# A change to a kernel

A Trainium2 kernel in raw Bass. Each change is traced through the code before it is run; then its result is given, and at the end why.

## The inputs

From the reference program:

~~~python
D_MODEL = 1024
BATCH = 1
SEQ = 1024
DEPTH = 2
DEC_BATCH = 1
DEC_SEQ = 32
PAST_LEN = 1024
CHUNK = 64
HEAD_DIM = 64
A_HEADS = 8
A_KV = 2
A_GROUP = A_HEADS // A_KV
IDX_HEADS = 4
IDX_DIM = 64
IDX_SCALE = (IDX_DIM ** -0.5) * (IDX_HEADS ** -0.5)
TOPK_MAX = 256
Q_BLOCK = 128
B_HEADS = 4
B_KV = 1
B_GROUP = B_HEADS // B_KV
WINDOW = 128
WIN_CHUNKS = WINDOW // CHUNK
M_HEADS = 4
N_MEM = 256
ROPE_THETA = 10000.0
EPS = 1e-6
A_W = A_HEADS * HEAD_DIM
B_W = B_HEADS * HEAD_DIM
M_W = M_HEADS * HEAD_DIM
MIX_W = A_W + B_W + M_W
IN_WIDTHS = (A_W, A_KV * HEAD_DIM, A_KV * HEAD_DIM, IDX_HEADS * IDX_DIM, IDX_DIM, IDX_HEADS,
             B_W, B_KV * HEAD_DIM, B_KV * HEAD_DIM, M_W, MIX_W)
IN_W = sum(IN_WIDTHS)
kernel_name = "hybrid_stream_dsa_swa_sink_mem_step"
_drawn_inputs = setup_inputs
def setup_inputs(seed: int = 0) -> dict:
    key = jax.random.key(seed)
    ks = jax.random.split(key, 18)
    f32 = jnp.float32
    nrm = lambda k, shape, scale: (jax.random.normal(k, shape, f32) * scale).astype(f32)
    return {
        "x_prompt": nrm(ks[0], (BATCH, SEQ, D_MODEL), 1.0),
        "x_sample": nrm(ks[1], (DEC_BATCH, DEC_SEQ, D_MODEL), 1.0),
        "mem_prompt": nrm(ks[2], (BATCH, N_MEM, D_MODEL), 1.0),
        "cache_a_k": nrm(ks[3], (DEPTH, DEC_BATCH, PAST_LEN, A_KV, HEAD_DIM), 1.0),
        "cache_a_v": nrm(ks[4], (DEPTH, DEC_BATCH, PAST_LEN, A_KV, HEAD_DIM), 1.0),
        "cache_idx_k": nrm(ks[5], (DEPTH, DEC_BATCH, PAST_LEN, IDX_DIM), 1.0),
        "cache_swa_k": nrm(ks[6], (DEPTH, DEC_BATCH, WINDOW, B_KV, HEAD_DIM), 1.0),
        "cache_swa_v": nrm(ks[7], (DEPTH, DEC_BATCH, WINDOW, B_KV, HEAD_DIM), 1.0),
        "cache_mem_k": nrm(ks[8], (DEPTH, DEC_BATCH, N_MEM, M_HEADS, HEAD_DIM), 1.0),
        "cache_mem_v": nrm(ks[9], (DEPTH, DEC_BATCH, N_MEM, M_HEADS, HEAD_DIM), 1.0),
        "g_norm": 1.0 + nrm(ks[10], (DEPTH, D_MODEL), 0.01),
        "w_in": nrm(ks[11], (DEPTH, D_MODEL, IN_W), D_MODEL ** -0.5),
        "sink": nrm(ks[12], (DEPTH, B_HEADS), 0.5),
        "g_mem": 1.0 + nrm(ks[13], (DEPTH, D_MODEL), 0.01),
        "w_mem_kv": nrm(ks[14], (DEPTH, D_MODEL, 2 * M_W), D_MODEL ** -0.5),
        "w_out": nrm(ks[15], (DEPTH, MIX_W, D_MODEL), MIX_W ** -0.5),
        "g_final": 1.0 + nrm(ks[16], (D_MODEL,), 0.01),
    }
def setup_inputs(seed=0):
    import zlib
    import numpy as np
    out = dict(_drawn_inputs(seed))
    spreads = {}
    factors = {'g_norm': 5.248, 'sink': 8.0, 'g_mem': 5.55, 'g_final': 5.716}
    for name, (base, spread) in spreads.items():
        noise = np.random.default_rng([zlib.crc32(name.encode()), seed]).standard_normal(out[name].shape)
        drawn = base * np.exp(spread * noise) if base else spread * noise
        out[name] = __import__('jax').numpy.asarray(drawn.astype(out[name].dtype))
    for name, factor in factors.items():
        out[name] = (out[name] * factor).astype(out[name].dtype)
    return out
~~~

## The kernel

This version passes the check below. Parts that the changes do not touch are left out, as marked.

~~~python
from contextlib import ExitStack
import concourse.bass as bass
from concourse import mybir
ALU = mybir.AluOpType
ACT = mybir.ActivationFunctionType
F32 = mybir.dt.float32
BF16 = mybir.dt.bfloat16
U32 = mybir.dt.uint32
I32 = mybir.dt.int32
AX_X = mybir.AxisListType.X
P = 128
D_MODEL = 1024
KD = D_MODEL // P
SEQ, DEC, PAST, N_MEM, DEPTH = 1024, 32, 1024, 256, 2
CHUNK, HD = 64, 64
NT = SEQ // P
SMP = NT
TILES = NT + 1
NTOK = SEQ + DEC
ROWS = [P] * NT + [DEC]
A_HEADS, A_KV, IDX_HEADS, B_HEADS, M_HEADS = 8, 2, 4, 4, 4
TOPK = min(256, SEQ // 4)
# ... lines 23 to 26 left out
NEG = -3.0e38
C_AQ, C_AK, C_AV, C_IQ, C_IK, C_IW, C_BQ, C_BK, C_BV, C_MQ, C_GATE, C_END = (
    0, 512, 640, 768, 1024, 1088, 1092, 1348, 1412, 1476, 1732, 2756)
R_IQ, R_AK, R_IK, R_BQ, R_BK, R_END = 0, 256, 384, 512, 768, 896
NKEYS = [P * (t + 1) for t in range(NT)] + [PAST + DEC]
KEY_OFF = [sum(NKEYS[:t]) for t in range(TILES + 1)]
SEARCHED = [t for t in range(TILES) if NKEYS[t] > TOPK]
NS = len(SEARCHED)
SLOT = [0, 2, 1, 3]
# ... lines 36 to 39 left out
THIRD = NTOK // 3
# ... lines 41 to 44 left out
def keys_of(item):
    t, kind, _ = item
    return NKEYS[t] if kind == "A" else N_MEM if kind == "M" else P if t == 0 else 2 * P if t < SMP else P + DEC
def groups_of(item):
    n = keys_of(item)
    blocks = [(b, min(P, n - b * P)) for b in range(-(-n // P))]
    at_once = P // ROWS[item[0]]
    if item[1] == "M":
        pairs = [(0, 1), (2, 3)] if at_once == 1 else [range(4)]
        return [[(h, b, w) for h in heads for b, w in blocks] for heads in pairs]
    whole = [blk for blk in blocks if blk[1] == P]
# ... lines 56 to 63 stand in the diff
    return -(-min(NKEYS[ITEMS[i][0]], 1024) // 512)
def ends_scores(i, j):
# ... lines 66 to 71 left out
def scores_by_batch(first, last):
    at, early = [[] for _ in range(last[len(ITEMS) - 1] + 1)], []
    for i in range(1, len(ITEMS)):
        units, before = score_steps(i), buffer_of(i)[1]
# ... lines 76 to 82 left out
def attention_steps():
    plan = batches()
    first, last = {}, {}
    for b, groups in enumerate(plan):
        for i, _ in groups:
            first.setdefault(i, b)
            last[i] = b
    early, scores = scores_by_batch(first, last)
# ... lines 91 to 106 left out
        done = t and (kind == "M" or ((kind, kv) == ("A", 1) and q == score_steps(q[1])[-1]))
# ... lines 108 to 118 left out
    steps, waiting, mixes = [("EXTRA",)] + early, [], []
    for b, groups in enumerate(plan):
# ... lines 121 to 130 left out
        steps += waiting
        waiting = [d for q in scores[b] for d in divisors(q)]
    steps += mixes + waiting + products(plan[-1])
    return steps + [s for t, c in ((NT - 1, 1), (SMP, 0)) for s in (("OUT", t, c), ("ADD", t, c))]
def scalar_order(steps):
    order, scores, last = [], [], None
    for s in steps:
# ... lines 138 to 144 stand in the diff
        last = s[0]
    return order + scores
def buffer_of(i):
# ... lines 148 to 157 stand in the diff
        steps += index[2:3]
# ... lines 159 to 168 stand in the diff
    for f in range(KD):
        if f == KD - 1:
            steps += [("QK", 0, 0)]
        steps.append(("GATE", f))
        if f == 0:
            steps.append(("QUERIES_T", SMP))
        steps += [("COUNT",)] * min(3 if f in (0, 3) else 2, SEARCH_STEPS - steps.count(("COUNT",)))
    assert steps.count(("COUNT",)) == SEARCH_STEPS
    return steps + attention_steps()
def kv_dmas(b, before):
    return sum(5 if t >= NT - 1 else 3 for t in range(b, before, 2))
# ... lines 180 to 192 left out
            a += 1
    return score, turn, att
# ... lines 195 to 203 stand in the diff
    return ROWS[n] if n < TILES else P
def turn_use(step, q=0):
    return TURN_USE[step + (("q", q),)]
def hybrid_stream_kernel(nc, x_prompt, x_sample, mem_prompt, cache_a_k, cache_a_v, cache_idx_k,
# ... lines 208 to 211 left out
    with ExitStack() as ctx:
        def sb(name, shape, dt=F32):
            return ctx.enter_context(nc.sbuf_tensor(name, shape, dt))
        first_sem = []
        def sem(name):
            s = ctx.enter_context(nc.semaphore(name))
            first_sem.append(s)
            return s
        score_ps = [ctx.enter_context(nc.psum_tensor(f"score_ps{b}", [P, 1024], F32)) for b in range(2)]
        turn_ps = [ctx.enter_context(nc.psum_tensor(f"turn_ps{b}", [P, 4, P], F32)) for b in range(2)]
        out_a_ps = ctx.enter_context(nc.psum_tensor("out_a_ps", [P, 4, P], F32))
        out_bm_ps = ctx.enter_context(nc.psum_tensor("out_bm_ps", [P, 4, P], F32))
# ... lines 224 to 229 stand in the diff
        sink_sb = sb("sink_sb", [P, B_HEADS])
        sumsq = sb("sumsq", [P, 16])
# ... lines 232 to 239 left out
        iqT = query_mem[:, 0:2 * NTOK].rearrange("p (j n) -> p j n", j=2)
        ikT = query_mem[:, 2 * NTOK:2 * NTOK + 2080]
# ... lines 242 to 252 left out
        bias = sb("bias", [P, KEY_OFF[TILES]])
        iw = sb("iw", [P, TILES, IDX_HEADS])
        iw_abs = sb("iw_abs", [P, TILES, IDX_HEADS])
        iw_sign = sb("iw_sign", [P, TILES, IDX_HEADS])
# ... lines 257 to 263 left out
        relu_sb = [work[:, 1056 * b:1056 * (b + 1)] for b in range(2)]
# ... lines 265 to 271 left out
        index_relu = [prob_bm[b][:, :] for b in range(2)]
        signs = [work[:, 3648 + 528 * c:4176 + 528 * c].bitcast(BF16) for c in range(len(BY_ACT))]
        cache_k_sb = work[:, 3648:4672].rearrange("p (b n) -> p b n", b=NT)
        cache_i_sb = work[:, 4672:5696].rearrange("p (b n) -> p b n", b=NT)
# ... lines 276 to 279 left out
        gate_w0 = work[:, 6720:7744].rearrange("p (k n) -> p k n", k=KD)
        extra_sb = sb("extra_sb", [DEC, 2, 4 * DEC])
# ... lines 282 to 288 stand in the diff
        found, bit, trial, flips, kept = (sb(n, [P, NS], U32) for n in ("found", "bit", "trial", "flips", "kept"))
        count, quota, margin, least, need = (sb(n, [P, NS]) for n in ("count", "quota", "margin", "least", "need"))
# ... lines 291 to 293 left out
        last_loaded = [sem(f"last_loaded{t}") for t in range(TILES)]
# ... lines 295 to 312 left out
        mem_stored = sem("mem_stored")
        rope_done = sem("rope_done")
# ... lines 315 to 321 stand in the diff
        gate_stored = [sem(f"gate_stored{b}") for b in range(2)]
        neg_top_done = sem("neg_top_done")
        prob_done = sem("prob_done")
        pv_done = sem("pv_done")
        inv_made = [sem(f"inv_made_{s}") for s in ("a", "bm")]
        divided = sem("divided")
        norm_written = [sem(f"norm_written_{s}") for s in ("a", "bm")]
        norm_loaded = [sem(f"norm_loaded_{s}") for s in ("a", "bm")]
        gate_scaled = [sem(f"gate_scaled_{s}") for s in ("a", "bm")]
# ... lines 331 to 334 left out
        dve_seq = sem("dve_seq")
        pool_seq = sem("pool_seq")
        layer_sems = list(first_sem)
        class Order:
            def __init__(self, eng, s):
                self.eng, self.sem, self.n = eng, s, 0
            def link(self, ins):
                self.n += 1
                ins.then_inc(self.sem, 1)
                self.eng.wait_ge(self.sem, self.n)
        def scores_made(eng, step):
            eng.wait_ge(score_full, SCORE_USE[step] + 1)
        def scores_taken(eng, step):
            u = SCORE_USE[step]
            eng.wait_ge(score_free[u % 2], u // 2 + 1)
        def turn_made(eng, step, q=0):
            eng.wait_ge(turn_full, turn_use(step, q) + 1)
        def turn_taken(eng, step, q=0):
# ... lines 353 to 363 stand in the diff
            b, is_a = buffer_of(i)[0], ITEMS[i][1] == "A"
            return (prob_a if is_a else prob_bm)[b], top[b + 2 * is_a], neg_top[b + 2 * is_a]
        def sum_cols(i, j):
# ... lines 367 to 369 left out
            return 8 + 4 * (j // 2) + j % 2 + (0 if kind == "B" else 2)
        def gate_banks(f):
            ps = score_ps[SCORE_USE[("GATE", f)] % 2]
# ... lines 373 to 383 left out
        def rope_rows(ops, eng, x, w, heads, r, t, seq, before, done):
            half = HD // 2
            def table(c0, c1):
                return rope_sb[0:r, t:t + 1, c0:c1].broadcast_to([r, heads, c1 - c0])
            if t:
                eng.wait_ge(done, t)
            ops.tensor_tensor(w[:, :, 0:half], x[:, :, half:HD], table(HD, HD + half), ALU.mult).then_inc(seq, 1)
            ops.tensor_tensor(w[:, :, half:HD], x[:, :, 0:half], table(HD + half, 2 * HD), ALU.mult
                              ).then_inc(seq, 1)
            eng.wait_ge(seq, before + 2)
            ops.tensor_tensor(x, x, table(0, HD), ALU.mult).then_inc(seq, 1)
            eng.wait_ge(seq, before + 3)
            ops.tensor_tensor(x, x, w, ALU.add).then_inc(done, 1)
        with nc.Block() as block:
            @block.sync
            def _(sp):
                sp.dma_start(rope_sb[:, 0:NT, :], rope_table[0:SEQ, :].rearrange("(t p) c -> p t c", p=P)
                             ).then_inc(rope_loaded, 16)
                sp.dma_start(rope_sb[0:DEC, SMP, :], rope_table[SEQ:NTOK, :]).then_inc(rope_loaded, 16)
                sp.wait_ge(rope_loaded, 32)
            @block.gpsimd
# ... lines 405 to 414 stand in the diff
                pool.wait_ge(start_made, 2)
                nc.gpsimd.affine_select(out=ident[:, :], in_=ident[:, :], compare_op=ALU.not_equal, fill=1.0,
                                        base=0, pattern=[[-1, P]], channel_multiplier=1).then_inc(start_made, 1)
                pool.wait_ge(start_made, 3)
                nc.gpsimd.memset(window_mask[0:CHUNK, 2 * P - CHUNK:], NEG).then_inc(start_made, 1)
                pool.wait_ge(start_made, 4)
                nc.gpsimd.memset(window_mask[CHUNK:P, 0:CHUNK], NEG).then_inc(start_made, 1)
                pool.wait_ge(start_made, 5)
        for layer in range(DEPTH):
            with nc.Block() as block:
                @block.sync
                def _(sp):
                    def w_cols(slot, c0, c1):
                        sp.dma_start(w_slot[slot][:, :, 0:c1 - c0],
                                     w_in[layer, :, c0:c1].rearrange("(k p) n -> p k n", p=P)
                                     ).then_inc(w_loaded[slot], 16)
# ... lines 431 to 521 left out
                    for f in range(KD):
                        scores_taken(sp, ("GATE", f))
                        for u in range(gate_stores(f)):
                            rows, block, half = slice(0, P), f, slice(0, P)
                            if f < 4:
                                rows = slice(HD * u, HD * (u + 1))
                                block, g = (2 * f + u) % 4, (2 * f + u) // 4
                                half = slice(HD * g, HD * (g + 1))
# ... lines 530 to 533 left out
                    def tile_load(t):
                        if t < 2:
                            for b in range(2):
                                sp.wait_ge(gate_stored[b], 16 * sum(gate_stores(f) for f in range(b, KD, 2)))
# ... lines 538 to 540 left out
                        for tile, rows in x_parts(t, layer):
                            sp.dma_start(tile, rows).then_inc(x_loaded[t % 2], 16)
                        sp.dma_start(gate_sb[t % 2][:, :, 0:ROWS[t]],
                                     gate_dram[:, :, t * P:t * P + ROWS[t]].rearrange("f p n -> p f n")
                                     ).then_inc(gate_loaded[t % 2], 16)
# ... lines 546 to 555 stand in the diff
                            src = rows[4 * u:4 * u + 4, :].rearrange("(a k) q -> a k q", a=1)
                            sp.dma_start(norm_sb[HD * u:HD * (u + 1), 4 * bm:4 * bm + 4, 0:r],
                                         src.broadcast_to([HD, 4, r])).then_inc(norm_loaded[bm], 16)
                    def x_store(t):
                        for c in range(2 if t < SMP else 1):
                            scores_taken(sp, ("OUT", t, c))
                        for tile, rows in x_parts(t):
                            sp.dma_start(rows, tile).then_inc(x_stored[t % 2], 16)
# ... lines 564 to 573 left out
                    for b in range(2):
                        sp.wait_ge(x_stored[b], 16 * sum(len(x_parts(t)) for t in range(b, TILES, 2)))
                        sp.wait_ge(kv_stored[b], 16 * kv_dmas(b, TILES))
                    sp.wait_ge(mem_stored, 16 * 6)
                @block.tensor
                def _(pe):
# ... lines 580 to 605 left out
                    for step in STEPS:
# ... lines 607 to 658 left out
                        elif kind == "GATE":
# ... lines 660 to 666 left out
                            at = P * (f % 4)
                            w = w_slot[f // 4][:, :, at:at + P] if f else gate_w0
                            for c, o in enumerate(gate_banks(f)):
                                for k in range(KD):
                                    last = nc.tensor.matmul(o, w[:, k, :], hT_v[:, k, THIRD * c:THIRD * (c + 1)],
                                                            start=(k == 0), stop=(k == KD - 1))
                            last.then_inc(score_full, 1)
                        elif kind == "KEYS_T":
                            t = step[1]
                            pe.wait_ge(rope_done, t + 1)
                            part = [raw[t % 2][0:ROWS[t], P * j:P * (j + 1)] for j in range(7)]
# ... lines 678 to 701 stand in the diff
                            pe.wait_ge(query_roped, t + 1)
                            part = [query_raw[t % 2][0:ROWS[t], P * j:P * (j + 1)] for j in range(6)]
                            turn(step, 0, part[0:4])
                            turn(step, 1, part[4:6])
                        elif kind == "EXTRA":
                            out = score_buffer(step)
                            for h in range(A_HEADS):
                                g, j = h // 4, h % 4
                                last = nc.tensor.matmul(out[0:DEC, 512 * g + DEC * j:512 * g + DEC * (j + 1)],
# ... lines 711 to 713 left out
                            last.then_inc(score_full, 1)
                        elif kind == "QK":
                            i, j = step[1:]
                            t, what, g = ITEMS[i]
# ... lines 718 to 722 left out
                            if what == "A":
                                c, head = 512 * (j % chunks_of(i)), 2 * g + j // chunks_of(i)
                                k0, w = (0 if t < SMP else SEQ) + c, min(512, NKEYS[t] - c)
# ... lines 726 to 804 left out
                def _(act):
                    def scores(step):
                        u = SCORE_USE[step]
                        act.wait_ge(score_full, u + 1)
                        return score_ps[u % 2], score_free[u % 2]
# ... lines 810 to 814 left out
                    for step in scalar_order(STEPS):
# ... lines 816 to 857 left out
                        elif kind == "KEYS":
# ... lines 859 to 861 left out
                            if t >= 2:
                                turn_made(act, ("KEYS_T", t - 2), 1)
                                act.wait_ge(kv_stored[b], 16 * kv_dmas(b, t))
                            second = 512 - C_IK
                            def put(dst, c0, c1):
                                if t == SMP:
                                    slot, at = (0, c0 - C_AK) if c1 <= C_IK else (1, c0 - C_IK)
# ... lines 869 to 886 left out
                            ins.then_inc(free, 1)
                        elif kind == "KEYS_T":
                            t = step[1]
                            r = ROWS[t]
                            bank, free = turned(step, 1)
                            nc.scalar.copy(bqT[:, :, t * P:t * P + r], bank[:, 0:2, 0:r])
# ... lines 893 to 917 stand in the diff
                            ps, free = scores(step)
                            if t >= 2:
                                turn_made(act, ("QUERIES_T", t - 2), 1)
                            src = ([ps[DEC * j:DEC * (j + 1), 0:256] for j in range(3)] if t == SMP else
                                   [ps[0:r, 256 * j:256 * (j + 1)] for j in range(3)])
# ... lines 923 to 926 left out
                            ins.then_inc(free, 1)
                        elif kind == "QUERIES_T":
                            t = step[1]
                            r = ROWS[t]
                            bank, free = turned(step, 0)
                            nc.scalar.copy(aqT[:, :, t * P:t * P + r], bank[:, :, 0:r]).then_inc(free, 1)
                            bank, free = turned(step, 1)
                            nc.scalar.copy(mqT[:, :, t * P:t * P + r], bank[:, 0:2, 0:r]).then_inc(free, 1)
                        elif kind == "GATE":
                            f = step[1]
                            _, free = scores(step)
                            if f >= 2:
                                act.wait_ge(gate_stored[f % 2], 16 * sum(gate_stores(e) for e in range(f % 2, f, 2)))
                            for c, o in enumerate(gate_banks(f)):
                                ins = nc.scalar.activation(gate_raw[f % 2][:, THIRD * c:THIRD * (c + 1)], o, ACT.Silu)
                            ins.then_inc(free, 1)
                        elif kind == "QK":
                            i, j = step[1:]
                            t, what, _ = ITEMS[i]
                            r = ROWS[t]
                            prob, _, neg_b = item_buffers(i)
                            if not ends_scores(i, j):
                                continue
                            act.wait_ge(neg_top_done, QK_DONE.index((i, j)) + 1)
                            if what == "A":
                                pair = j // chunks_of(i)
                                for u in range(A_KV):
                                    head, neg = 2 * u + pair, neg_b[0:r, 2 * pair + u:2 * pair + u + 1]
                                    p, col = prob[0:r, 1056 * head:1056 * head + NKEYS[t]], sum_cols(i, head)
                                    ins = nc.scalar.activation(p, p, ACT.Exp, bias=neg, scale=SM_SCALE,
                                                               accum_out=sums[t % 2][0:r, col:col + 1])
# ... lines 958 to 976 stand in the diff
                            w, n = group[0][2], r * len(group)
                            bank, free = turned(step)
                            if a >= 4:
                                act.wait_ge(pv_done, a - 3)
                            nc.scalar.copy(prob_t[a % 4][0:w, 0:n], bank.rearrange("p k n -> p (k n)")[0:w, 0:n]).then_inc(free, 1)
                @block.gpsimd
                def _(pool):
                    for step in STEPS:
                        kind = step[0]
                        if kind == "SQUARE":
# ... lines 987 to 989 left out
                            nc.gpsimd.tensor_scalar(meansq[0:r, n:n + 1], sumsq[0:r, n:n + 1], 1.0 / D_MODEL, EPS,
                                                    ALU.mult, ALU.add).then_inc(mean_done, 1)
# ... lines 992 to 1001 left out
                        elif kind == "GATE_SCALE":
# ... lines 1003 to 1005 left out
                            pool.wait_ge(norm_loaded[bm], 32 * t)
                            nc.gpsimd.tensor_tensor(gate_sb[t % 2][:, k, 0:r], gate_sb[t % 2][:, k, 0:r],
                                                    norm_sb[:, k, 0:r], ALU.mult).then_inc(gate_scaled[bm], 1)
                @block.vector
                def _(dve):
                    order = Order(dve, dve_seq)
                    link = order.link
                    def signal(ins, s, value):
                        ins.then_inc(s, 1)
                        dve.wait_ge(s, value)
                    def scores(step):
                        u = SCORE_USE[step]
                        dve.wait_ge(score_full, u + 1)
                        return score_ps[u % 2], score_free[u % 2]
# ... lines 1020 to 1099 left out
                    for step in STEPS:
                        kind = step[0]
                        if kind == "SQUARE":
# ... lines 1103 to 1105 left out
                            nc.vector.tensor_scalar(x_sb[n % 2][0:r, :], x_sb[n % 2][0:r, :], rstd[0:r, n:n + 1], None,
                                                    ALU.mult).then_inc(x_normed, 1)
                        elif kind == "NORM":
# ... lines 1109 to 1112 left out
                            for q in range(2):
# ... lines 1114 to 1117 left out
                                nc.vector.tensor_tensor(dst, bank[:, :, 0:r], g.broadcast_to([P, 4, r]), ALU.mult
                                                        ).then_inc(free, 1)
# ... lines 1120 to 1133 left out
                        elif kind == "KEYS_T":
                            t = step[1]
                            r = ROWS[t]
                            bank, free = turned(step, 0)
                            k0 = t * P if t < SMP else SEQ + PAST
                            nc.vector.tensor_copy(iqT[:, :, t * P:t * P + r], bank[:, 0:2, 0:r])
# ... lines 1140 to 1163 stand in the diff
                                    link(nc.vector.memset(s, 0.0))
                                    link(nc.vector.memset(s[0:CHUNK, NKEYS[t] - CHUNK:], NEG))
# ... lines 1166 to 1168 left out
                        elif kind == "QK":
                            i, j = step[1:]
                            t, what, g = ITEMS[i]
                            r = ROWS[t]
                            prob, top_b, neg_b = item_buffers(i)
                            ps, free = scores(step)
                            if j == 0 and buffer_of(i)[1] is not None:
                                probs_turned(dve, buffer_of(i)[1])
                            if what == "A":
                                pair, c = j // chunks_of(i), j % chunks_of(i)
                                n, k0, at, top_at = NKEYS[t], KEY_OFF[t], 512 * c, 2 * pair
                                w = min(512, n - at)
                                for u in range(A_KV):
                                    col, head = top_at + u, 1056 * (2 * u + pair)
# ... lines 1183 to 1190 left out
                                if n > 1024:
                                    at, c = 1024, 0
                                    for u in range(A_KV):
                                        col, head = top_at + u, 1056 * (2 * u + pair)
                                        ins = nc.vector.tensor_tensor_reduce(
                                            prob[0:r, head + at:head + n],
                                            extra_sb[:, u, DEC * (2 * g + pair):DEC * (2 * g + pair + 1)],
                                            bias[0:r, k0 + at:k0 + n], 1.0, top_b[0:r, 4 + col:5 + col],
                                            ALU.add, ALU.max, top_b[0:r, col:col + 1])
                                    link(ins)
                                nc.vector.tensor_scalar(neg_b[0:r, top_at:top_at + 2],
                                                        top_b[0:r, 4 * c + top_at:4 * c + top_at + 2], -SM_SCALE, None,
# ... lines 1203 to 1218 stand in the diff
                                                                    op0=ALU.mult, op1=ALU.max))
                                link(nc.vector.tensor_scalar(neg_b[0:r, :], top_b[0:r, 0:4], -1.0, None, ALU.mult))
                                nc.vector.tensor_tensor(sink_arg[t % 2][0:r, :], sink_sb[0:r, :], neg_b[0:r, :], ALU.add
                                                        ).then_inc(neg_top_done, 1)
                            else:
                                nc.vector.tensor_scalar(neg_b[0:r, :], top_b[0:r, 0:4], -SM_SCALE, None, ALU.mult
                                                        ).then_inc(neg_top_done, 1)
                        elif kind == "EXTRA":
                            ps, free = scores(step)
                            signal(nc.vector.tensor_copy(extra_sb[:, :, :], ps[0:DEC, :].rearrange(
                                "p (g n) -> p g n", g=2)[:, :, 0:4 * DEC]), free, SCORE_USE[step] // 2 + 1)
                        elif kind == "SCALE":
                            t, bm = step[1:]
                            r, b = ROWS[t], t % 2
                            for i in [ITEMS.index((t, k, 0)) for k in "BM"] if bm else [ITEMS.index((t, "A", 1))]:
                                probs_written(dve, i, len(score_steps(i)) - 1)
                            if bm:
                                both = sums[b][0:r, 8:16].rearrange("p (u k) -> p u k", u=2)[:, :, 0:2]
# ... lines 1237 to 1245 stand in the diff
                            r, prob = ROWS[t], item_buffers(i)[0]
                            probs_written(dve, i, len(score_steps(i)) - 1)
                            cols = [sum_cols(i, slot) for slot in range(4)]
                            if what == "B":
                                for u in range(2):
                                    at = slice(cols[2 * u], cols[2 * u] + 2)
                                    ins = nc.vector.tensor_tensor(sums[t][0:r, at], sums[t][0:r, at],
                                                                  sink_exp[t][0:r, 2 * u:2 * u + 2], ALU.add)
                                link(ins)
                            for u in range(2):
                                at = slice(cols[2 * u], cols[2 * u] + 2)
                                ins = nc.vector.reciprocal(inv_sum[t][0:r, at], sums[t][0:r, at])
                            link(ins)
                            for slot in range(4):
                                at = (1056 if what == "A" else 256) * slot
# ... lines 1261 to 1264 left out
                        elif kind == "PT" and copied_by_dve(ATT_GROUP[step[1:]]):
# ... lines 1266 to 1268 left out
                            bank, free = turned(step)
                            if a >= 4:
                                dve.wait_ge(pv_done, a - 3)
                            nc.vector.tensor_copy(prob_t[a % 4][0:w, 0:n], bank.rearrange("p k n -> p (k n)")[0:w, 0:n]).then_inc(free, 1)
# ... lines 1273 to 1357 left out
    half = HD // 2
# ... lines 1359 to 1363 left out
def kernel(**inputs):
# ... lines 1365 to 1370 left out
    for name in _INS:
        a = _np.ascontiguousarray(inputs[name])
        arrays[f"in_{name}_dram"] = a
        args.append(nc.dram_tensor(f"in_{name}_dram", a.shape, _mybir.dt.from_np(a.dtype), kind="ExternalInput").ap())
    table = rope_constants()
    arrays["rope_table_dram"] = table
    args.append(nc.dram_tensor("rope_table_dram", table.shape, F32, kind="ExternalInput").ap())
    args.append(nc.dram_tensor("x_scratch", (NTOK, D_MODEL), F32, kind="Internal").ap())
    args.append(nc.dram_tensor("gate_scratch", (KD, P, NTOK), F32, kind="Internal").ap())
    args.append(nc.dram_tensor("norm_scratch", (2, 2, 8, P), F32, kind="Internal").ap())
    for i, shape in enumerate(_OUTS):
        args.append(nc.dram_tensor(f"out_{i}_dram", shape, F32, kind="ExternalOutput").ap())
# ... lines 1383 to 1385 left out
~~~

## The check

Each version is built for the chip and then run in the instruction-level simulator with its race detector on. The run must end, and the outputs must be finite and agree with the reference within bounds. A version can fail by a data race, a semaphore race, a deadlock, NaN or inf, wrong values, a read of memory that it has not written, or a refusal by the build. The simulator fills memory that was never written with NaN and refuses most reads of bytes that still belong to an earlier tile. The race detector takes semaphore waits and drains, with what follows from them, as order. Queue order serves between TensorE's matmuls and transposes, except in the row-tile case below; on another engine it does not order a compute instruction's write after an earlier compute instruction's read, whatever the distance. It also counts as data races, when nothing orders them, two engines on one PSUM bank and 32-partition quadrant, reads included; two matmuls from different row tiles of one tiling mode into one bank and quadrant; and two Pool instructions in which different Q7 cores both read or both write the same 16 partitions, the cores being counted from each operand's start partition. A wait on an engine's compute instruction covers its earlier compute instructions. Most reads of SBUF or PSUM bytes last written under another tensor's name are refused, padding included.

## Change 1, to the kernel above

~~~diff
--- before.py
+++ after.py
@@ -56,8 +56,6 @@
     parts = [whole[k:k + at_once] for k in range(0, len(whole), at_once)] + [[blk] for blk in blocks if blk[1] < P]
     order = range(4) if item[1] == "A" else (0, 2, 1, 3)
     return [[(h, b, w) for b, w in part for h in order] for part in parts]
-def reads_scores(item):
-    return item[1] == "M" or (item[1] == "B" and item[0] == SMP)
 def score_steps(i):
     return [("QK", i, j) for j in range(2 * chunks_of(i) if ITEMS[i][1] == "A" else 1)]
 def chunks_of(i):
@@ -138,7 +136,7 @@
         if last == "PT" != s[0]:
             order += scores
             scores = []
-        if s[0] == "QK" and s[1] and not reads_scores(ITEMS[s[1]]):
+        if s[0] == "QK" and s[1]:
             scores.append(s)
         else:
             order.append(s)
@@ -148,10 +146,12 @@
     same = [n for n, it in enumerate(ITEMS) if (it[1] == "A") == (ITEMS[i][1] == "A")]
     at = same.index(i)
     return at % 2, same[at - 2] if at >= 2 else None
+def index_steps(t):
+    return [("INDEX", t, hp, c) for hp in range(IDX_HEADS // 2) for c in range(-(-NKEYS[t] // 512))]
 def plan():
     steps = [("SQUARE", 0), ("SQUARE", 1), ("NORM", 0), ("NORM", 1)]
     for t in range(TILES):
-        index = [("INDEX", t - 2, h) for h in range(IDX_HEADS) if t - 2 in SEARCHED]
+        index = index_steps(t - 2) if t - 2 in SEARCHED else []
         steps += [("SQUARE", t + 2), ("KEYS", t)] + index[0:1] + [("NORM", t + 2)] + index[1:2]
         if t:
             steps.append(("KEYS_T", t - 1))
@@ -159,10 +159,11 @@
         if t >= TILES - CACHE_GROUPS:
             steps.append(("CACHE", t - TILES + CACHE_GROUPS))
         steps += index[3:4] + [("ROPE", t)]
-    steps += [("INDEX", NT - 1, h) for h in range(IDX_HEADS)] + [("KEYS_T", SMP)]
+    steps += index_steps(NT - 1) + [("KEYS_T", SMP)]
+    last = index_steps(SMP)
     for h, filler in enumerate([("QUERIES", 0), ("MEM", 0), ("MEM", 1)]):
-        steps += [filler, ("INDEX", SMP, h)]
-    steps.append(("INDEX", SMP, IDX_HEADS - 1))
+        steps += [filler] + last[2 * h:2 * h + 2]
+    assert len(last) == 6
     steps += [("TOPK",), ("MEM_T", 0), ("MEM_T", 1)]
     for t in range(1, TILES):
         steps += [("QUERIES", t), ("QUERIES_T", t - 1)] + [("COUNT",)] * 2
@@ -195,9 +196,12 @@
 ITEMS = item_list()
 STEPS = plan()
 SCORE_USE, TURN_USE, ATT_GROUP = numbered(STEPS)
+INDEX_STEPS = [s for s in STEPS if s[0] == "INDEX"]
 QK_DONE = [s[1:] for s in STEPS if s[0] == "QK" and ends_scores(*s[1:])]
 def copied_by_dve(a):
     return a % 5 in (1, 3)
+def norm_writes(t):
+    return sum(-(-ROWS[n] // 32) for n in range(1, t + 1))
 def gate_stores(f):
     return 2 if f < 4 else 1
 def norm_rows(n):
@@ -224,6 +228,7 @@
         ident = sb("ident", [P, P])
         rope_sb = sb("rope_sb", [P, TILES, 128])
         window_mask = sb("window_mask", [P, 2 * P])
+        no_mask = sb("no_mask", [P, 2 * P])
         half_neg = sb("half_neg", [P, 16])
         one = sb("one", [P, 1])
         gamma = sb("gamma", [P, 2, KD])
@@ -282,7 +287,8 @@
         sums = [sb(f"sums{b}", [P, 16]) for b in range(2)]
         sink_exp = [sb(f"sink_exp{b}", [P, B_HEADS]) for b in range(2)]
         sink_arg = [sb(f"sink_arg{b}", [P, B_HEADS]) for b in range(2)]
-        inv_sum = [sb(f"inv_sum{b}", [P, 16]) for b in range(2)]
+        inv_sum = [sb(f"inv_sum{b}", [P, 32]) for b in range(2)]
+        inv_turned = [[sb(f"inv_turned{b}_{bm}", [P, 32]) for bm in range(2)] for b in range(2)]
         norm_sb = sb("norm_sb", [P, KD, P])
         top = [sb(f"top{b}", [P, 8]) for b in range(4)]
         neg_top = [sb(f"neg_top{b}", [P, 4]) for b in range(4)]
@@ -315,7 +321,6 @@
         kv_stored = [sem(f"kv_stored{b}") for b in range(2)]
         iw_done = sem("iw_done")
         score_added = sem("score_added")
-        extra_free = sem("extra_free")
         trial_ready = sem("trial_ready")
         act_counted = sem("act_counted")
         query_roped = sem("query_roped")
@@ -353,11 +358,7 @@
             g = turn_use(step, q)
             eng.wait_ge(turn_free[g % 2], g // 2 + 1)
         def probs_written(eng, i, j):
-            if reads_scores(ITEMS[i]):
-                scores_taken(eng, ("QK", i, j))
-            else:
-                before = QK_DONE[:QK_DONE.index((i, j)) + 1]
-                eng.wait_ge(prob_done, sum(not reads_scores(ITEMS[n]) for n, _ in before))
+            eng.wait_ge(prob_done, QK_DONE.index((i, j)) + 1)
         def probs_turned(eng, i):
             turn_made(eng, ("PT", i, len(groups_of(ITEMS[i])) - 1))
         def item_buffers(i):
@@ -405,10 +406,13 @@
             def _(pool):
                 nc.gpsimd.memset(ident[:, :], 0.0).then_inc(start_made, 1)
                 nc.gpsimd.memset(half_neg[:, :], -0.5)
+                nc.gpsimd.memset(no_mask[:, :], 0.0)
                 nc.gpsimd.memset(one[:, :], 1.0)
                 nc.gpsimd.memset(iw[:, :, :], 0.0)
                 nc.gpsimd.memset(sumsq[:, :], 1.0)
                 nc.gpsimd.memset(count[:, :], 0.0)
+                for b in range(2):
+                    nc.gpsimd.memset(inv_sum[b][:, :], 0.0)
                 for i, t in enumerate(SEARCHED):
                     nc.gpsimd.memset(quota[:, i:i + 1], float(2 * TOPK - NKEYS[t]) if t in BY_ACT else float(TOPK))
                 nc.gpsimd.memset(window_mask[:, :], 0.0).then_inc(start_made, 1)
@@ -546,10 +550,10 @@
                     def norm_turn(t, bm):
                         r, rows = ROWS[t], norm_dram[t % 2, bm, :, 0:ROWS[t]]
                         sp.wait_ge(inv_made[bm], t)
-                        with nc.allow_non_contiguous_dma("a head's sums lie one to a partition"):
-                            sp.dma_start(rows.rearrange("c q -> q c"), inv_sum[t % 2][0:r, 8 * bm:8 * bm + 8]
+                        for q in range(0, r, 32):
+                            sp.dma_start(rows[:, q:q + 32], inv_turned[t % 2][bm][q + 8 * bm:q + 8 * bm + 8, :]
                                          ).then_inc(norm_written[bm], 16)
-                        sp.wait_ge(norm_written[bm], 16 * t)
+                        sp.wait_ge(norm_written[bm], 16 * norm_writes(t))
                         if t >= 2:
                             sp.wait_ge(gate_scaled[bm], t - 1)
                         for u in range(2):
@@ -678,24 +682,19 @@
                             turn(step, 0, part[0:4])
                             turn(step, 1, part[4:7])
                         elif kind == "INDEX":
-                            t, h = step[1:]
-                            if h == 0:
+                            t, hp, c = step[1:]
+                            if (hp, c) == (0, 0):
                                 turn_taken(pe, ("KEYS_T", t), 0)
                                 if t == SMP:
                                     turn_taken(pe, ("KEYS_T", t), 1)
-                            r, half, k0 = ROWS[t], HD * (h % 2), 0 if t < SMP else SEQ
+                            r, k0 = ROWS[t], (0 if t < SMP else SEQ) + 512 * c
+                            w = min(512, NKEYS[t] - 512 * c)
                             out = score_buffer(step)
-                            q = iqT[half:half + HD, h // 2, t * P:t * P + r]
-                            for c in range(0, NKEYS[t], 512):
-                                w = min(512, NKEYS[t] - c)
-                                if c < 1024:
-                                    o = out[0:r, c:c + w]
-                                else:
-                                    if h:
-                                        pe.wait_ge(extra_free, h)
-                                    o = out_bm_ps[0:r, 0, 0:w]
-                                last = nc.tensor.matmul(o, q, ikT[half:half + HD, k0 + c:k0 + c + w],
-                                                        start=True, stop=True)
+                            for u in range(2):
+                                half = slice(HD * u, HD * (u + 1))
+                                last = nc.tensor.matmul(out[0:r, 512 * u:512 * u + w],
+                                                        iqT[half, hp, t * P:t * P + r],
+                                                        ikT[half, k0:k0 + w], start=True, stop=True)
                             last.then_inc(score_full, 1)
                         elif kind == "QUERIES_T":
                             t = step[1]
@@ -893,25 +892,17 @@
                             k0 = t * P if t < SMP else SEQ + P
                             nc.scalar.copy(bkT[:, k0:k0 + r], bank[:, 2, 0:r]).then_inc(free, 1)
                         elif kind == "INDEX":
-                            t, h = step[1:]
-                            r, n = ROWS[t], NKEYS[t]
-                            u = IDX_HEADS * SEARCHED.index(t) + h
+                            t, hp, c = step[1:]
+                            r, w, u = ROWS[t], min(512, NKEYS[t] - 512 * c), INDEX_STEPS.index(step)
                             ps, free = scores(step)
                             act.wait_ge(iw_done, t + 1)
-                            relu = (index_relu if t < SMP else relu_sb)[u % 2]
-                            if (t, h) == (SMP, 0):
-                                for b in range(2):
-                                    act.wait_ge(kv_stored[b], 16 * kv_dmas(b, TILES))
                             if u >= 2:
-                                act.wait_ge(score_added, u - 1)
-                            scale = iw_abs[0:r, t, h:h + 1]
-                            ins = nc.scalar.activation(relu[0:r, 0:min(n, 1024)], ps[0:r, 0:min(n, 1024)],
-                                                       ACT.Relu, scale=scale)
+                                act.wait_ge(score_added, 2 * (u - 1))
+                            for k in range(2):
+                                at = slice(512 * k, 512 * k + w)
+                                ins = nc.scalar.activation(index_relu[u % 2][0:r, at], ps[0:r, at], ACT.Relu,
+                                                           scale=iw_abs[0:r, t, 2 * hp + k:2 * hp + k + 1])
                             ins.then_inc(free, 1)
-                            if n > 1024:
-                                ins = nc.scalar.activation(relu[0:r, 1024:n], out_bm_ps[0:r, 0, 0:n - 1024],
-                                                           ACT.Relu, scale=scale)
-                                ins.then_inc(extra_free, 1)
                         elif kind == "QUERIES":
                             t = step[1]
                             r, b = ROWS[t], t % 2
@@ -958,19 +949,14 @@
                                 ins.then_inc(prob_done, 1)
                                 continue
                             w = keys_of(ITEMS[i])
-                            direct = reads_scores(ITEMS[i])
-                            if direct:
-                                ps, free = scores(step)
-                                if buffer_of(i)[1] is not None:
-                                    probs_turned(act, buffer_of(i)[1])
                             if what == "B":
                                 nc.scalar.activation(sink_exp[t % 2][0:r, :], sink_arg[t % 2][0:r, :], ACT.Exp)
                             for slot in range(4):
                                 at, col = slice(256 * slot, 256 * slot + w), sum_cols(i, slot)
-                                ins = nc.scalar.activation(prob[0:r, at], ps[0:r, at] if direct else prob[0:r, at],
+                                ins = nc.scalar.activation(prob[0:r, at], prob[0:r, at],
                                                            ACT.Exp, bias=neg_b[0:r, slot:slot + 1], scale=SM_SCALE,
                                                            accum_out=sums[t % 2][0:r, col:col + 1])
-                            ins.then_inc(free if direct else prob_done, 1)
+                            ins.then_inc(prob_done, 1)
                         elif kind == "PT" and not copied_by_dve(ATT_GROUP[step[1:]]):
                             a, r = ATT_GROUP[step[1:]], ROWS[ITEMS[step[1]][0]]
                             group = groups_of(ITEMS[step[1]])[step[2]]
@@ -1140,24 +1126,25 @@
                             nc.vector.tensor_copy(akT[:, k0:k0 + r], bank[:, 2, 0:r])
                             nc.vector.tensor_copy(ikT[:, k0:k0 + r], bank[:, 3, 0:r]).then_inc(free, 1)
                         elif kind == "INDEX":
-                            t, h = step[1:]
-                            r, n = ROWS[t], NKEYS[t]
-                            u = IDX_HEADS * SEARCHED.index(t) + h
-                            if n > 1024:
-                                dve.wait_ge(extra_free, h + 1)
-                            else:
-                                scores_taken(dve, step)
-                            s, rl = bias[0:r, KEY_OFF[t]:KEY_OFF[t] + n], (index_relu if t < SMP else relu_sb)[u % 2][0:r, 0:n]
-                            sign = iw_sign[0:r, t, h:h + 1]
-                            if h == 0:
-                                ins = nc.vector.tensor_scalar(s, rl, sign, None, ALU.mult)
-                            else:
-                                ins = nc.vector.scalar_tensor_tensor(out=s, in0=rl, scalar=sign, in1=s,
-                                                                     op0=ALU.mult, op1=ALU.add)
-                            signal(ins, score_added, u + 1)
-                            if h == IDX_HEADS - 1 and t < SMP:
-                                link(nc.vector.memset(s[0:CHUNK, n - CHUNK:n], NEG))
+                            t, hp, c = step[1:]
+                            r, n, u = ROWS[t], NKEYS[t], INDEX_STEPS.index(step)
+                            w = min(512, n - 512 * c)
+                            scores_taken(dve, step)
+                            s = bias[0:r, KEY_OFF[t] + 512 * c:KEY_OFF[t] + 512 * c + w]
+                            for k in range(2):
+                                rl = index_relu[u % 2][0:r, 512 * k:512 * k + w]
+                                sign = iw_sign[0:r, t, 2 * hp + k:2 * hp + k + 1]
+                                if (hp, k) == (0, 0):
+                                    ins = nc.vector.tensor_scalar(s, rl, sign, None, ALU.mult)
+                                else:
+                                    ins = nc.vector.scalar_tensor_tensor(out=s, in0=rl, scalar=sign, in1=s,
+                                                                         op0=ALU.mult, op1=ALU.add)
+                                signal(ins, score_added, 2 * u + k + 1)
+                            if hp == IDX_HEADS // 2 - 1 and 512 * c + w == n and t < SMP:
+                                link(nc.vector.memset(s[0:CHUNK, w - CHUNK:w], NEG))
                         elif kind == "TOPK":
+                            for b in range(2):
+                                dve.wait_ge(kv_stored[b], 16 * kv_dmas(b, TILES))
                             for t in range(TILES):
                                 if t not in SEARCHED:
                                     s = bias[:, KEY_OFF[t]:KEY_OFF[t + 1]]
@@ -1203,16 +1190,14 @@
                                                         ALU.mult).then_inc(neg_top_done, 1)
                                 continue
                             w = keys_of(ITEMS[i])
-                            if reads_scores(ITEMS[i]):
-                                s4 = ps[0:r, :].rearrange("p (h n) -> p h n", h=4)[:, :, 0:w]
-                                link(nc.vector.tensor_reduce(top_b[0:r, 0:4], s4, AX_X, ALU.max))
-                            else:
-                                for slot in range(4):
-                                    at = slice(256 * slot, 256 * slot + w)
-                                    ins = nc.vector.tensor_tensor_reduce(
-                                        prob[0:r, at], ps[0:r, at], window_mask[0:r, 2 * P - w:2 * P],
-                                        1.0, -3.4e38, ALU.add, ALU.max, top_b[0:r, slot:slot + 1])
-                                signal(ins, free, SCORE_USE[step] // 2 + 1)
+                            masked = what == "B" and t < SMP
+                            mask = window_mask[0:r, 2 * P - w:2 * P] if masked else no_mask[0:r, 0:w]
+                            for slot in range(4):
+                                at = slice(256 * slot, 256 * slot + w)
+                                ins = nc.vector.tensor_tensor_reduce(
+                                    prob[0:r, at], ps[0:r, at], mask, 1.0, -3.4e38, ALU.add, ALU.max,
+                                    top_b[0:r, slot:slot + 1])
+                            signal(ins, free, SCORE_USE[step] // 2 + 1)
                             if what == "B":
                                 link(nc.vector.scalar_tensor_tensor(out=top_b[0:r, 0:4], in0=top_b[0:r, 0:4],
                                                                     scalar=SM_SCALE, in1=sink_sb[0:r, :],
@@ -1237,9 +1222,10 @@
                                 link(nc.vector.tensor_tensor(both, both, sink_exp[b][0:r, :].rearrange(
                                     "p (u k) -> p u k", u=2), ALU.add))
                             if t >= 3:
-                                dve.wait_ge(norm_written[bm], 16 * (t - 2))
+                                dve.wait_ge(norm_written[bm], 16 * norm_writes(t - 2))
                             at = slice(8 * bm, 8 * bm + 8)
-                            nc.vector.reciprocal(inv_sum[b][0:r, at], sums[b][0:r, at]).then_inc(inv_made[bm], 1)
+                            link(nc.vector.reciprocal(inv_sum[b][0:r, at], sums[b][0:r, at]))
+                            nc.vector.transpose(inv_turned[b][bm][0:r, :], inv_sum[b][0:r, :]).then_inc(inv_made[bm], 1)
                         elif kind == "DIVIDE":
                             i = step[1]
                             t, what, _ = ITEMS[i]
~~~

### Trace

1. Hunks, in order.
- `reads_scores` is removed. `scalar_order` now defers every QK with `s[1]` nonzero.
- `index_steps(t)` makes INDEX steps (t, hp, c): two heads in one score buffer, 512 keys per step. `plan` is adapted, with `assert len(last) == 6`.
- `INDEX_STEPS` and `norm_writes` are new.
- New or wider SBUF: `no_mask` [P,256], `inv_sum` 16 to 32 columns, four `inv_turned` [P,32].
- `extra_free` is removed. `probs_written` uses only `prob_done`.
- Pool memsets `no_mask` and `inv_sum`.
- `norm_turn` stores 32-query pieces from `inv_turned`.
- PE, ACT and DVE INDEX are rewritten. The `kv_stored` wait moves from ACT to DVE's TOPK.
- M and SMP-B QK go through `prob` on DVE, then exp in place on ACT. SCALE adds a DVE transpose.

2. Step counts. SEARCHED is t = 2..8, since NKEYS[2] = 384 > 256. Tiles 2 and 3 give 2 steps, 4 to 7 give 4, and SMP (1056 keys) has 3 chunks, so 6. The loop takes `index[0:1]`, `[1:2]`, `[2:3]`, `[3:4]`, at most 4 for t-2 = 6. Tile 7 is added whole, and `last[2*h:2*h+2]` covers 0..5. Every step is issued once.

3. PE INDEX. u = 0 uses partitions 0..63 and columns 0..w; u = 1 uses partitions 64..127 and columns 512... Could two row tiles share a bank? 512 fp32 is one 2 KiB bank, and the Trainium skill's PSUM page makes different row tiles on one bank the hazard. Here each row tile has its own bank, and `score_buffer(step)` guards reuse. For SMP c = 2, w = 32 and k0 = 2048, ending at 2080, the width of `ikT`. The out_bm_ps use vanishes along with its `extra_free` waits, so nothing printed waits on that name.

4. ACT INDEX. Head 2*hp+k matches the old h//2 and h%2. Reuse of `index_relu[u % 2]`: ACT waits `2 * (u - 1)`, and DVE's step u-2 ends at 2(u-2)+2, the same number. u = 2 waits 2; the last step, u = 2+2+4*4+6-1 = 25, waits 48. Width 1024 fits four 256-column slots of `prob_bm`. The old SMP third chunk is now c = 2.

5. DVE INDEX. `scores_taken` waits for ACT's relu. (hp, k) = (0,0) overwrites the chunk and the other three accumulate, each followed by a `signal` wait, so the read-modify-write of `s` is ordered. The mask lands at `512*c + w == n`: t = 4, c = 1, w = 128 gives columns 64..128 of that chunk, the tile's last 64. It agrees with the old place.

6. The moved `kv_stored` wait. Its old purpose was ACT's write of `relu_sb` in `work`, which INDEX no longer makes. DVE now waits before TOPK, and DVE's later `prob_a` writes follow it. ACT's MEM writes used to follow the old wait too; do they alias `raw`? The layout and MEM lines are left out, so this stays unsettled.

7. M and SMP-B QK. DVE waits `probs_turned` of the buffer's former user, writes four slots into `prob`, then signals `free`. The mask is `no_mask[0:r, 0:w]` with w = 256 or 160, inside 256 columns, and Pool wrote it before `start_made` reached 2, in an earlier block. One PSUM input and one SBUF input are legal. ACT waits `neg_top_done`, incremented after DVE's waits, so its in-place exp sees complete rows.

8. `prob_done` numbering. Each finished QK increments it once on ACT. ACT must follow QK_DONE order: item 0 runs at once and the rest are queued in step order. `("QK", 0, 0)` stands in `plan`, and `scores_by_batch` starts at 1, which fits a one-step item 0. The counts then agree.

9. Could deferral deadlock ACT? A deferred exp is flushed at the first non-PT step after a PT run. If an M item's PT stood in the very next run, ACT would wait on itself through PE. A and early B items already lived under this rule, and `attention_steps` is generated per item. The batch lines are left out, and no printed line gives M a shorter distance. No cycle can be shown.

10. The transpose. `inv_sum[b][0:r, :]` is [r,32]; blocks of 32x32 turn independently, as the Trainium skill's VectorE page says. So row q + c of `inv_turned` holds column c of queries q..q+31. The DMA reads rows q+8*bm to q+8*bm+8, shape [8,32], into `rows[:, q:q+32]`: shapes agree for r = 128 (q = 0,32,64,96) and r = 32. All 32 columns were zeroed by Pool, so nothing unwritten is read. RAW: `link(...)` waits for the reciprocal before the transpose.

11. `norm_written`. norm_writes(1) = 4, (2) = 8, (7) = 28, (8) = 29. SP waits 16 times that before its next use for the same bm, so increments of t and t+1 cannot mix. DVE at t = 3 waits 64, covering the stores of t = 1 from `inv_turned[1]`; at t = 8 it waits 16*24. The buffer reuse closes.

12. New WAR inside `inv_sum`. The transpose for one bm reads the other bm's columns as well. Does the next reciprocal on that buffer wait? For bm = 1 after bm = 0, `link(nc.vector.tensor_tensor(both, ...` runs first and its wait covers the earlier transpose. For bm = 0 at t after bm = 1 at t-2, the intervening QKs carry `link` and `signal` waits. For bm = 0 directly after bm = 1 of the same t, no printed wait in SCALE would stand between; whether that adjacency occurs depends on item and batch lines left out. A QK between the two closes it.

13. Space. Growth is 1024 + 128 + 512 bytes per partition; the total cannot be formed.

14. Weighing. Counts, banks, shapes and reuse waits all agree in the printed lines. Riskiest new access: the full-width transpose read of `inv_sum`, closed for bm = 1 by `link(... both ...)` and elsewhere by QK links, with same-tile adjacency as the leftover doubt (a data race). Next come ACT's deferral (deadlock) and the moved `kv_stored` wait. The forecast is a pass.

Verdict before the run: it passes the check (chance of passing: 70 in 100).

### Result

The version failed with a data race.

~~~text
RaceCondition: Single-core race (core 0)
WRITE(inv_sum0) without proper synchronization with prior op READ(inv_sum0) which is DVE instruction #1199, but this WRITE is only synchronized with DVE instructions through #1198.
Prior Instruction I-5686 : DVE StreamTranspose wait:S[dve_seq]>=489 out=[dt.float32@inv_turned0_1_set:[[32, 32], [1, 32]]] in=[dt.float32@inv_sum0_set:[[32, 32], [1, 32]]]  update:S[inv_made_bm]++1
Current Instruction I-5689 : DVE Reciprocal wait:S[norm_written_a]>=384 out=[dt.float32@inv_sum0_set:[[32, 32], [1, 8]]] in=[dt.float32@sums0_set:[[16, 32], [1, 8]]]  update:S[dve_seq]++1
~~~

## Trying a fix

Step 12 found this: the same-tile adjacency. DVE #1199, writing `inv_turned0_1`, is bm = 1's transpose; I-5689 is bm = 0's reciprocal at t = 8, since 384 = 16 * norm_writes(6). Waiting on the transpose's own `inv_made[bm]` covers every later `inv_sum` write.

~~~diff
--- before.py
+++ after.py
@@ -1226,5 +1226,5 @@
                             at = slice(8 * bm, 8 * bm + 8)
                             link(nc.vector.reciprocal(inv_sum[b][0:r, at], sums[b][0:r, at]))
-                            nc.vector.transpose(inv_turned[b][bm][0:r, :], inv_sum[b][0:r, :]).then_inc(inv_made[bm], 1)
+                            signal(nc.vector.transpose(inv_turned[b][bm][0:r, :], inv_sum[b][0:r, :]), inv_made[bm], t)
                         elif kind == "DIVIDE":
                             i = step[1]
~~~

`signal` keeps the single increment that SP counts and makes DVE wait until the transpose has finished, so no later reciprocal can overtake its read. The value t matches SP's `sp.wait_ge(inv_made[bm], t)`; tiles scaled out of order would deadlock, which SP's own count speaks against. No space is added. The failing access stands at the last tile, so most of a layer had run already; a later value error or second race is the remaining risk. A pass is likely. Chance of passing: 85 in 100.

The patched version passed the check.

The run confirms that making DVE wait for its transpose cures the race, and that no second fault failed the check behind it; a chip was not run. The wait is a real order. The order of the SCALE steps stands in left-out lines; as no deadlock came, the count reached t at every one of them. It gives up letting DVE's next instruction start before the transpose has finished.

## Why change 1 failed

The deciding rule is the check's: queue order on an engine other than TensorE does not order a compute instruction's write after an earlier compute instruction's read. Before the change each DMA read just its own 8 columns, under the `norm_written` waits. The new transpose for bm = 1 reads all 32 columns on DVE, among them the 8 that the reciprocal for bm = 0 writes.

The code suggests that a chip's results would not suffer: for bm = 1 the DMA stores rows 8..15 of each block, and columns 0..7 land in rows 0..7 (chip not run). The patch thus supplies an order that the check asks for; no stored value is seen to depend on it.

The trace in hindsight. Step 12 stopped short. It asked the right question, found that "no printed wait in SCALE would stand between" the two, left the adjacency to lines not printed, and rested on "A QK between the two closes it". No printed line supplies that QK.

In the printed SCALE branch the only DVE waits before the reciprocal for bm = 0 are `probs_written` (ACT's `prob_done`) and `norm_written` (DMA). Neither covers the transpose. The tail `steps += mixes + waiting + products(plan[-1])` also gives no ground for relying on a later QK at the last tile.

Step 14 named a data race as the leftover doubt but still ranked a pass first. Its statement that the reuse waits "all agree in the printed lines" was false for `inv_sum`. Step 11's counts stand, but its wait protects `inv_turned`, whereas the race is on `inv_sum`. The bm = 1 case in step 12 is sound, since the linked `tensor_tensor` comes before that reciprocal.

The passing run of the patched version shows the doubts of steps 6 and 9 to be harmless under the check: neither a deadlock nor a race from the moved `kv_stored` wait showed.

To carry over. When a change puts a wider read on an engine other than TensorE, check that a semaphore wait or a drain orders the next write to any byte it reads after that read, even bytes whose copied values are discarded. Before the write, the writing engine may wait on the read itself, on a later compute instruction of the reading engine, or on something that itself waited for either. A wait by the consumer on another engine does not serve by itself.
